# A change to a kernel

A Trainium2 kernel in Tile. Each change is traced through the code before it is run; then its result is given, and at the end why.

## The inputs

From the reference program:

~~~python
D_MODEL = 1024
BATCH = 1
SEQ = 256
DEPTH = 1
HEAD_DIM = 64
NSA_HEADS = D_MODEL // (2 * HEAD_DIM)
NSA_KV_GROUPS = max(1, NSA_HEADS // 4)
NSA_HPG = NSA_HEADS // NSA_KV_GROUPS
NSA_CMP_LEN = 32
NSA_CMP_STRIDE = 16
NSA_CMP_HID = 128
NSA_SEL_BLOCK = 64
NSA_SEL_TOP = 16
NSA_WINDOW = 512
NSA_Q_CHUNK = 64
MOBA_HEADS = D_MODEL // (2 * HEAD_DIM)
MOBA_BLOCK = 256
MOBA_TOP = 3
MOBA_Q_CHUNK = 32
N_EXPERTS = 32
TOP_K = 4
D_FF = 1024
SWIGLU_LIMIT = 7.0
SWIGLU_ALPHA = 1.702
MOE_BLOCK = 128
EPS = 1e-6
NEG = -1e30
FORCE_SCORE = 1e4
NSA_W = NSA_HEADS * HEAD_DIM
NSA_KV_W = NSA_KV_GROUPS * HEAD_DIM
MOBA_W = MOBA_HEADS * HEAD_DIM
MIX_W = NSA_W + MOBA_W
IN_WIDTHS = (NSA_W, NSA_KV_W, NSA_KV_W, NSA_KV_W, NSA_KV_W, NSA_KV_W, NSA_KV_W,
             3 * NSA_HEADS, MOBA_W, MOBA_W, MOBA_W)
IN_W = sum(IN_WIDTHS)
_gather_blocks = jax.vmap(jax.vmap(lambda blocks, idx: blocks[idx]))
DEPTH_2 = 2
N_META = 16
N_MIXERS = 2
SB_HEADS = 16
Q_BLOCK = 128
LRU_BLOCKS = 8
def setup_inputs(seed=0):
    out = dict(first_inputs(seed))
    for name, value in second_inputs(seed + 1).items():
        if name != "x":
            out[name + "_2"] = value
    return out
def setup_inputs(seed=0):
    import zlib
    import numpy as np
    out = dict(_drawn_inputs(seed))
    spreads = {}
    factors = {'ada_b': 2.932,
     'ln1_g': 8.0,
     'ln2_g': 4.435,
     'nsa_q_gain': 8.0,
     'nsa_k_gain': 8.0,
     'nsa_cmp_pos': 3.545,
     'moba_q_gain': 8.0,
     'moba_k_gain': 8.0,
     'router_b': 3.46,
     'exp_b1': 8.0,
     'exp_b2': 42.502,
     'norm_mix_2': 3.074,
     'lru_conv_b_2': 49.584,
     'lru_b_rg_2': 200.0,
     'lru_b_ig_2': 163.539,
     'norm_final_2': 23.533,
     'norm_mlp_2': 6.531}
    for name, (base, spread) in spreads.items():
        noise = np.random.default_rng([zlib.crc32(name.encode()), seed]).standard_normal(out[name].shape)
        drawn = base * np.exp(spread * noise) if base else spread * noise
        out[name] = jnp.asarray(drawn.astype(out[name].dtype))
    for name, factor in factors.items():
        out[name] = (out[name] * factor).astype(out[name].dtype)
    return out
~~~

## The kernel

This version passes the check below. Parts that the changes do not touch are left out, as marked.

~~~python
from contextlib import ExitStack
import numpy as np
import concourse.bass as bass
from concourse import mybir
F32 = mybir.dt.float32
F32R = mybir.dt.float32r
BF16 = mybir.dt.bfloat16
I32 = mybir.dt.int32
U32 = mybir.dt.uint32
AF = mybir.ActivationFunctionType
ALU = mybir.AluOpType
AX = mybir.AxisListType
# ... lines 13 to 16 left out
S = 256
META = 16
NT = META + S
N_EXP = 32
N_WIDE = 2
# ... lines 22 to 42 left out
    mm = np.zeros((128, 16))
# ... lines 44 to 101 left out
class Stream:
    def __init__(self, nc, raw, spl, depth, ahead, cut):
        self.nc, self.raw, self.spl = nc, raw, spl
        self.items, self.units, self.raws = [], [], []
        self.left, self.tiles, self.done = [], {}, {}
        self.base = self.n_load = self.n_split = self.n_get = self.n_raw = 0
        self.ahead, self.cut = ahead, cut
        self.limit = self.hold = None
        self.bufs = [(lambda: raw.tile([128, 2048], F32, name="wraw", tag="wraw"), None, -1)] * depth
    def widen(self, places, until):
        self.bufs = [(p, until, -1) for p in places] + self.bufs
        self.pump()
    def add(self, parts, units):
        i = len(self.items)
        self.left.append(len(units))
        if units == ["raw"]:
            self.raws.append(i)
        else:
            self.units += [(i, u) for u in units]
        self.items.append(parts)
# ... lines 122 to 167 left out
    def get_raw(self):
        i = self.raws[self.n_raw]
        self.n_raw += 1
        def used():
            self.left[i] = 0
            del self.tiles[i]
            self.pump()
        return self.tiles[i], used
def _v(pattern, **kw):
    return lambda t: t.rearrange(pattern, **kw)
# ... lines 178 to 189 left out
class Ker:
    def __init__(self, ctx, tc, A, coff, tap=None):
        self.ctx, self.tc, self.nc, self.A = ctx, tc, tc.nc, A
# ... lines 193 to 195 left out
    def pool(self, name, bufs=1, space=None, ctx=None):
        kw = {"space": space} if space is not None else {}
        return (ctx or self.ctx).enter_context(self.tc.tile_pool(name=name, bufs=bufs, **kw))
    def fill(self, n=1):
        for _ in range(n):
            if self.bg:
                self.bg.pop(0)()
    def at(self, n, f):
# ... lines 204 to 218 left out
        self.nc.scalar.copy(out=hi, in_=x)
        self.nc.vector.tensor_tensor(out=lo, in0=x, in1=hi.bitcast(F32), op=ALU.subtract)
    def mm3(self, o, wh, wl, xh, xl, first, last):
        mm = self.nc.tensor.matmul
        mm(o, lhsT=wh, rhs=xh, start=first, stop=False)
        mm(o, lhsT=wh, rhs=xl, start=False, stop=False)
        mm(o, lhsT=wl, rhs=xh, start=False, stop=last)
# ... lines 226 to 245 left out
        return self.arena.tile(shape, dt, name=name, tag="ar_" + tag)
    def widen(self, tags, until):
        self.st.widen([lambda t=t: self.ar(t, [128, 2048], F32, "wraw_" + t) for t in tags], until)
    def widen_split(self, until):
        st = self.st
        st.widen([lambda: st.spl.tile([128, 2048], F32, name="wraw_s", tag="wsp") for _ in range(5)], until)
    def setup(self):
        nc, A = self.nc, self.A
# ... lines 254 to 260 left out
        def c(name):
            o, n = self.koff[name]
            return self.cst[:, o:o + n]
# ... lines 264 to 273 left out
    def queue_pre(self):
        A, st = self.A, self.st
# ... lines 276 to 317 left out
        for c in range(2):
            cs = slice(c * 512, c * 512 + 512)
# ... lines 320 to 326 left out
    def ada(self, s, pool, tag):
        nc = self.nc
        st = {}
        def bank(name):
            return pool.tile([128, 512], F32, name=name, tag=tag, bufs=1)
        def part(q):
            def go():
                t, used = self.st.get_raw()
                if q == 0:
                    st["ps"] = bank("adap")
                ps = st["ps"][:, 0:256]
                for i in range(2):
                    c = self.cond[:, 2 * q + i:2 * q + i + 1].to_broadcast([128, 32])
                    for j in range(4):
                        o = i * 1024 + j * 256
                        nc.tensor.matmul(ps[32 * j:32 * j + 32], lhsT=c, rhs=t[:, o:o + 256], start=(q == i == 0),
                                         stop=(q == 3 and i == 1))
                used()
                if q == 3:
                    nc.vector.tensor_copy(out=self.acc[:, s % 2], in_=ps)
# ... lines 347 to 357 left out
        st = self.st
        for _ in range(n):
# ... lines 360 to 364 left out
        ps = self.ps_d.tile([128, 512], F32, name="dps", tag="dps")
# ... lines 366 to 374 left out
    def dense_v(self, xh, xl, evac):
        mm = self.nc.tensor.matmul
        ps = [self.ps_d.tile([128, 512], F32, name="dps", tag="dps") for _ in range(2)]
        for u in range(2):
            wh, wl = (x.rearrange("p (k m) -> p k m", k=4) for x in self.st.get())
            for k4 in range(4):
                k = 4 * u + k4
                for c in range(2):
                    cs = slice(c * 128, c * 128 + 128)
# ... lines 384 to 391 left out
    def pre(self):
        nc, A, tc = self.nc, self.A, self.tc
        h = self.h
        X = slice(META, NT)
        ident = self.c("ident")
        with ExitStack() as ctx:
# ... lines 398 to 431 left out
            s1, s0 = self.ada(1, pa, "tp"), self.ada(0, self.ps_m, "ot")
# ... lines 433 to 467 left out
    def mixer(self, H, L):
# ... lines 469 to 475 left out
        ident = self.c("ident")
        nop = lambda: None
# ... lines 478 to 501 left out
        def hid_part(i):
            def go():
                w1, used = self.st.get_raw()
                w1 = w1.rearrange("p (l h) -> p l h", l=16)
                ps = self.ps_m.tile([128, 512], F32, name="hid", tag="m")
                for l in range(16):
                    j = l % 4
                    nc.tensor.matmul(ps[32 * j:32 * j + 32, 0:128], lhsT=kc[i][:, l], rhs=w1[:, l], start=(l < 4),
                                     stop=(l >= 12))
                used()
                x = state["hid", i] = self.vvt[:, 256 + 128 * i:384 + 128 * i]
                nc.vector.tensor_copy(out=x, in_=ps[:, 0:128])
            return go
        def hid_turn(i):
            def go():
                ps = self.ps_m.tile([128, 512], F32, name="hid", tag="m")
                nc.tensor.matmul(ps[:, 0:32], lhsT=state["hid", i], rhs=sel, start=True, stop=True)
                hidden(i, ps)
# ... lines 520 to 540 left out
        kr = pp.tile([128, 4, 32], F32, name="kr")
# ... lines 542 to 565 left out
        def ev_norm(group, i, n):
            def evac(m, ps):
# ... lines 568 to 573 left out
                sg = state[group]
# ... lines 575 to 582 left out
        def scaled(group, i, gain):
            def go():
                t = zs[group][:, i]
                ps = self.ps_m.tile([128, 512], F32, name="hb", tag="m")
                nc.tensor.matmul(ps[:, 0:S], lhsT=self.spread[:, 2 * i:2 * i + 2].rearrange("p a b -> p (a b)"),
                                 rhs=state[group, "r"][:, 0], start=True, stop=True)
                nc.vector.scalar_tensor_tensor(out=t, in0=t, scalar=gain, in1=ps[:, 0:S], op0=ALU.mult, op1=ALU.mult)
# ... lines 590 to 628 left out
        cs = ptt[:, 1792:2048].rearrange("p (a b) -> p a b", a=16)
# ... lines 630 to 658 left out
        def attend(n, t, q, k, v, heads, g, first, last):
# ... lines 660 to 694 left out
            def turn():
                for a in range(2):
                    tp = (self.ps_m if a else pa).tile([128, 512], F32, name="tp", tag="m" if a else "tp")
                    for b in range(3):
                        nc.tensor.transpose(tp[:, b * 128:b * 128 + 128], p[:, a, b * 128:b * 128 + 128], ident)
                    if a:
                        nc.vector.tensor_copy(out=pt[:, a], in_=tp[:, 0:384])
                    else:
                        nc.scalar.copy(out=pt[:, a], in_=tp[:, 0:384])
# ... lines 704 to 716 left out
            return scores, soft, turn, values
        ats = []
        for t in range(4):
            hd2 = (t, t + 4)
            ats.append(attend(2 * t, t, qn[:, t], ksel, lambda a, b: vsw[:, b, 64 * a:64 * a + 64], hd2, gate(1, t), "c", False))
            ats.append(attend(2 * t + 1, t, qn[:, t], kwin, lambda a, b: vsw[:, b, 128 + 64 * a:192 + 64 * a], hd2, gate(2, t),
                              None, True))
        for t in range(4):
            ats.append(attend(8 + t, 4 + t, qm[:, t], kmo[:, t],
# ... lines 726 to 728 left out
        for i in range(n + 2):
            if i == 8:
                n_nsa = len(steps)
            if i >= 2:
                steps.append(ats[i - 2][2])
            if i < n:
                steps.append(ats[i][0])
# ... lines 736 to 740 left out
            steps.append(end)
        self.bg = [cvals, cscores, nop, csoft, nop, cturn] + steps[:n_nsa]
# ... lines 743 to 748 left out
        self.bg = [nop]
# ... lines 750 to 753 left out
        for i in range(2):
            self.dense_v(H, L, lambda c, ps, i=i: nc.scalar.copy(out=vm[:, c, i * 256:i * 256 + 256], in_=ps))
        while state.get("done", -1) < 3:
            self.fill()
        g1 = self.mod[:, 16:24]
        def w_out_half(t0, after):
            for u in range(4):
                wh, wl = (x.rearrange("p (k m) -> p k m", k=4) for x in self.st.get())
                for j in range(2):
                    m = 2 * u + j
                    ms = slice(j * 128, j * 128 + 128)
                    ps = self.ps_d.tile([128, 512], F32, name="dps", tag="dps")
                    for k in range(4):
# ... lines 767 to 770 left out
                        if k % 2:
                            self.fill()
# ... lines 773 to 777 left out
        self.fill(len(self.bg))
        self.side_to(0)
        self.b1a = self.ar("s6", [64, 2048], F32, "b1a")
        for j in range(2):
            nc.sync.dma_start(out=self.b1a[32 * j:32 * j + 32], in_=self.A["exp_b1"][0])
        self.b1 = self.ar("b1", [128, 2048], F32R, "b1")
        self.route_early()
        self.widen(("r0", "r1", "r2", "r3"), self.post_first)
        w_out_half(4, self.route_tile)
    def route_early(self):
        nc, A, pp, oc = self.nc, self.A, self.pp, self.oc
        ident = self.c("ident")
# ... lines 790 to 795 left out
        nc.vector.tensor_tensor(out=self.rwa, in0=rw, in1=a2.unsqueeze(2).to_broadcast([128, 8, 32]), op=ALU.mult)
# ... lines 797 to 802 left out
        self.before, self.onesb = cast("before", BF16, pp), cast("ones", BF16, pp)
# ... lines 804 to 810 left out
    def route_bias(self):
# ... lines 812 to 815 left out
        nc.vector.tensor_tensor(out=t, in0=rw, in1=self.mod[:, 24:32].unsqueeze(2).to_broadcast([128, 8, 32]), op=ALU.mult)
        u = self.xn[:, 0, 256:288]
        nc.vector.tensor_reduce(out=u, in_=t.rearrange("p k e -> p e k"), axis=AX.X, op=ALU.add)
        nc.vector.scalar_tensor_tensor(out=u[0:32], in0=self.c("ident")[0:32, 0:32], scalar=self.V("rb")[0:32], in1=u[0:32],
# ... lines 820 to 826 left out
    def route_tile(self, m):
# ... lines 828 to 837 left out
        def products():
            for c in range(2):
                ts = slice(c * 128, c * 128 + 128)
                nc.tensor.matmul(self.lt[:, 32 * c:32 * c + 32], lhsT=x[:, ts], rhs=self.rwa[:, m], start=(m == c == 0),
                                 stop=(m == 7 and c == 1))
            for c in range(2):
                nc.tensor.transpose(self.nat[c][m // 4][:, m % 4 * 128:m % 4 * 128 + 128], x[:, c * 128:c * 128 + 128],
                                    self.c("ident"))
            if m in (3, 6, 7):
                o, n = {3: (0, 512), 6: (0, 384), 7: (384, 128)}[m]
                for c in range(2):
                    nc.scalar.activation(out=self.xn[:, c, 512:512 + n], in_=self.nat[c][m // 4][:, o:o + n], func=AF.Square, scale=2.0 ** -5,
                                         accum_out=self.ms[:, c, m // 3:m // 3 + 1] if m < 7 else self.ms[:, c, 0:1])
        self.later(products, m == 7)
        if m == 4:
# ... lines 853 to 859 stand in the diff
        nc, A, tc, pp, oc = self.nc, self.A, self.tc, self.pp, self.oc
# ... lines 861 to 867 stand in the diff
        iota = self.c("iota")
        rn = self.rn = self.cp.tile([128, 3, 2], F32, name="rn")
        ms = pp.tile([128, 2], F32, name="mst")
        nc.vector.tensor_reduce(out=ms, in_=self.ms[:, :, 0:3], axis=AX.X, op=ALU.add)
        self.rsqrt(rn[:, 0], ms, rn[:, 1], rn[:, 2])
# ... lines 873 to 880 left out
        def rows(q, c, e):
            o = slice(q * 512, q * 512 + 512)
            r, hi, lo, x = rn[:, 0, c:c + 1], self.h2h[:, c, o], self.h2l[:, c, o], self.nat[c][q]
            if e is nc.scalar:
                e.activation(out=hi, in_=x, func=AF.Copy, scale=r)
            elif e is nc.vector:
                e.scalar_tensor_tensor(out=lo, in0=x, scalar=r, in1=hi.bitcast(F32), op0=ALU.mult, op1=ALU.subtract)
            else:
                nc.scalar.activation(out=xn[:, c, o], in_=x, func=AF.Copy, scale=r)
# ... lines 890 to 915 left out
        slot = self.slotp = pp.tile([128, 2, 32], F32, name="slot")
# ... lines 917 to 920 left out
        self.xs = {}
        pick, self.early = self.gather(0)
        pick()
        rows(0, 1, nc.vector)
        for _ in range(3):
            self.early.pop(0)()
        kr = pp.tile([32, 32], F32, name="keyr")
        kc = pp.tile([32, 4], F32, name="keyc")
        nc.vector.scalar_tensor_tensor(out=kr, in0=rk[0:32, 64:96], scalar=-64.0, in1=oc("keyrow")[0:32], op0=ALU.mult,
# ... lines 930 to 932 left out
        nc.vector.tensor_scalar(out=kr, in0=kr, scalar1=kc[:, 0:1], scalar2=None, op0=ALU.is_gt)
        nc.vector.tensor_reduce(out=kc[:, 1:2], in_=kr, axis=AX.X, op=ALU.add)
        P = self.P = mp.tile([32, 32], F32, name="P")
        nc.vector.tensor_scalar(out=P, in0=iota[0:32, 0:32], scalar1=kc[:, 1:2], scalar2=None, op0=ALU.is_equal)
        ids = self.ps_d.tile([128, 512], F32, name="ids", tag="dps")
        mm(ids[0:1, 0:32], lhsT=self.c("pcol")[0:32, 0:1], rhs=P, start=True, stop=True)
# ... lines 939 to 941 left out
        for c in range(2):
            nc.tensor.transpose(tp[0:32, c * 128:c * 128 + 128], slot[:, c], ident)
        sT = self.sT = self.k1[0:32]
        nc.vector.tensor_copy(out=sT[:, 0:256], in_=tp[0:32, 0:256])
        ps = self.ps_d.tile([128, 512], F32, name="slp", tag="dps")
        for c in range(2):
            mm(ps[:, c * 32:c * 32 + 32], lhsT=sT[:, c * 128:c * 128 + 128], rhs=P, start=True, stop=True)
# ... lines 949 to 955 left out
            nc.scalar.activation(out=self.g4[:, c], in_=mx[:, c, 0:4], func=AF.Exp, bias=sm[:, c:c + 1],
                                 accum_out=sm[:, 2 + c:3 + c])
        nc.vector.tensor_tensor(out=eq, in0=iota[:, 0:32].unsqueeze(1).to_broadcast([128, 8, 32]),
                                in1=ixf.rearrange("p c j -> p (c j)").unsqueeze(2).to_broadcast([128, 8, 32]), op=ALU.is_equal)
        self.P2 = mp.tile([128, 32], F32R, name="P2")
# ... lines 961 to 971 stand in the diff
        nc = self.nc
        r = pool.tile([128, 2], F32, name="gr")
        nc.vector.reciprocal(out=r, in_=self.sm[:, 2:4])
        g = pool.tile([128, 2, 4], F32, name="gn")
        nc.vector.tensor_tensor(out=g, in0=self.g4, in1=r.unsqueeze(2).to_broadcast([128, 2, 4]), op=ALU.mult)
        eg = pool.tile([128, 8, 32], F32, name="geq")
        nc.vector.tensor_tensor(out=eg, in0=self.eq, in1=g.rearrange("p c j -> p (c j)").unsqueeze(2).to_broadcast([128, 8, 32]),
# ... lines 979 to 983 left out
    def gates_t(self, G, ps):
        for c in range(2):
            self.nc.tensor.transpose(ps[0:32, c * 128:c * 128 + 128], G[:, c], self.c("ident"))
        return ps[0:32, 0:256]
    def gate_steps(self):
        nc, mp = self.nc, self.arena
        self.GT = mp.tile([32, S], F32, name="GT")
        self.SG = mp.tile([128, 512], F32R, name="SG")
        sg0 = self.ar("sg", [32, 512], F32, "sg0")
        gates = []
        def by_token():
            gates.append(self.gates(self.ep))
        def by_expert():
            g = self.gates_t(gates[0], self.pm.tile([128, 512], F32, name="gtt", tag="m"))
            nc.vector.tensor_copy(out=self.sT[:, 256:512], in_=g)
            nc.scalar.copy(out=self.GT, in_=g)
        def by_place():
            tq = self.pm.tile([128, 512], F32, name="slp", tag="m")
            nc.tensor.matmul(tq[0:32], lhsT=self.P, rhs=self.sT, start=True, stop=True)
            nc.gpsimd.tensor_copy(out=self.SG[64:128], in_=self.c("negsel")[64:128, 0:1].to_broadcast([64, 512]))
            nc.scalar.copy(out=self.SG[0:32], in_=tq[0:32])
            nc.vector.tensor_tensor(out=sg0, in0=tq[0:32], in1=self.SG[0:32].bitcast(F32), op=ALU.subtract)
            nc.scalar.copy(out=self.SG[32:64], in_=sg0)
        def bias2(m):
            def go():
                pb = self.pm.tile([128, 512], F32, name="pb", tag="m")
                nc.tensor.matmul(pb[:, 0:S], lhsT=self.b2[:, m * 128:m * 128 + 128], rhs=self.GT, start=True, stop=True)
                nc.vector.scalar_tensor_tensor(out=self.h[:, m, META:NT], in0=pb[:, 0:S], scalar=self.mod[:, 40 + m:41 + m],
# ... lines 1012 to 1018 stand in the diff
            ov = self.ov = mp.tile([32, S], F32, name="ov")
            nc.vector.tensor_scalar(out=ov, in0=self.sT[:, 0:256], scalar1=kc[:, 0:1], scalar2=None, op0=ALU.is_ge)
            nc.vector.tensor_reduce(out=kc[:, 1:2], in_=ov, axis=AX.X, op=ALU.add)
            self.nov = mp.tile([1, 1], I32, name="nov")
            self.over = kc
        def count():
            po = self.pm.tile([128, 512], F32, name="nov", tag="m")
            nc.tensor.matmul(po[0:1, 0:1], lhsT=self.over[:, 1:2], rhs=self.one[0:32], start=True, stop=True)
            nc.vector.tensor_copy(out=self.nov, in_=po[0:1, 0:1])
        nop = lambda: None
        return [nop, by_token, nop, by_expert, nop, by_place, beyond, nop, count], [bias2(m) for m in range(8)]
    def overflow(self):
        nc, A, tc = self.nc, self.A, self.tc
        h = self.h
        X = slice(META, NT)
        n = nc.values_load(self.nov[0:1, 0:1], min_val=0, max_val=1024, skip_runtime_bounds_check_because="a count of tokens")
        with tc.If(n > 0):
            ep, pm = self.ep, self.pm
# ... lines 1037 to 1039 left out
            for k in range(8):
                rb = pm.tile([128, 512], F32, name="ovt", tag="m")
                for c in range(2):
                    nc.tensor.transpose(rb[:, c * 128:c * 128 + 128], xr[:, c, k * 128:k * 128 + 128], self.c("ident"))
                nc.scalar.activation(out=h2[:, k], in_=rb[:, 0:S], func=AF.Identity, bias=self.mod[:, 24 + k:25 + k],
                                     scale=self.a2[:, k:k + 1])
            ovd = tc.dram_tile([32, S], F32, name="ovd")
            g = self.gates_t(self.gates(ep), pm.tile([128, 512], F32, name="ovt", tag="m"))
            nc.vector.tensor_tensor(out=self.ov, in0=self.ov, in1=g, op=ALU.mult)
            nc.sync.dma_start(out=ovd, in_=self.ov)
            with tc.For_i(0, N_EXP, 1) as e:
                wb = self.ar("s5", [128, 2048], F32, "ovb")
                gb, bb = wb[:, 1024:1024 + S], wb[:, 1536:1552]
                nc.sync.dma_start(out=gb, in_=ovd[bass.ds(e, 1), :].to_broadcast([128, S]))
                nc.sync.dma_start(out=bb, in_=A["exp_b1"][0, bass.ds(e, 1), :].rearrange("a (m p) -> p (a m)", p=128))
                act = self.ar("s6", [128, 8, S], F32, "ova")
                for m in range(8):
                    w = self.ar("s1", [128, 2, 8, 128], F32, "ovw")
                    for j in range(2):
                        o = j * 1024 + m * 128
                        nc.sync.dma_start(out=w[:, j], in_=A["exp_w1"][0, bass.ds(e, 1), :, o:o + 128]
                                          .rearrange("a (k p) n -> p (a k) n", p=128))
                    pu = self.pu.tile([128, 2, 512], F32, name="ovp", tag="y")
                    pu = [pu[:, j, 0:S] for j in range(2)]
                    for j in range(2):
                        for k in range(8):
                            nc.tensor.matmul(pu[j], lhsT=w[:, j, k], rhs=h2[:, k], start=(k == 0), stop=(k == 7))
                    gl = ep.tile([128, 2, S], F32, name="ovx", tag="S")
                    g, l = gl[:, 0], gl[:, 1]
                    nc.vector.tensor_scalar(out=g, in0=pu[0], scalar1=bb[:, m:m + 1], scalar2=7.0, op0=ALU.add, op1=ALU.min)
                    nc.vector.tensor_scalar(out=l, in0=pu[1], scalar1=bb[:, 8 + m:9 + m], scalar2=7.0, op0=ALU.add,
# ... lines 1071 to 1073 left out
                    nc.scalar.activation(out=g, in_=g, func=AF.Sigmoid, scale=1.702)
                    nc.vector.tensor_tensor(out=act[:, m], in0=l, in1=g, op=ALU.mult)
                for m in range(8):
                    w = self.ar("s1", [128, 8, 128], F32, "ovw2")
                    nc.sync.dma_start(out=w, in_=A["exp_w2"][0, bass.ds(e, 1), :, m * 128:m * 128 + 128]
                                      .rearrange("a (k p) n -> p (a k) n", p=128))
                    py = pm.tile([128, 512], F32, name="ovy", tag="m")[:, 0:S]
                    for k in range(8):
                        nc.tensor.matmul(py, lhsT=w[:, k], rhs=act[:, k], start=(k == 0), stop=(k == 7))
                    y = ep.tile([128, S], F32, name="ovo", tag="gj")
# ... lines 1084 to 1086 left out
    GROUPS = [[(0, 2, 64)], [(2, 4, 64)], [(6, 4, 64)], [(10, 2, 64), (30, 1, 128)], [(12, 4, 64)], [(16, 4, 64)],
              [(20, 2, 64), (31, 1, 128)], [(22, 4, 64)], [(26, 4, 64)]]
    def queue_moe(self):
        A, st = self.A, self.st
        st.hold = len(st.units)
        self.jobs = []
# ... lines 1093 to 1101 stand in the diff
                return slice(p, p + 1)
            if p not in regs:
# ... lines 1104 to 1123 stand in the diff
        with ExitStack() as ctx:
            self.ep = self.pool("ep", ctx=ctx)
            self.pu = self.pool("pu", 1, PSUM, ctx=ctx)
            self.pm = self.pool("pm", 2, PSUM, ctx=ctx)
            n = len(self.jobs)
            ctxs = {}
            self.b2 = self.ep.tile([32, 1024], F32, name="b2")
            nc.scalar.dma_start(out=self.b2, in_=self.A["exp_b2"][0])
            self.bg, bias2 = self.gate_steps()
            early = self.early
            self.gather_bank = lambda: self.pm.tile([128, 512], F32, name="gp", tag="m")
            for i in range(n + 1):
# ... lines 1136 to 1143 stand in the diff
                    self.mm1(self.jobs[i], c, tiles, early)
                    self.fill(len(self.bg))
                    first, second = self.act_steps(self.jobs[i], ctxs[i])
                    self.bg += first
                    if i == 0:
                        self.fill(2)
                out = []
                if i >= 1:
# ... lines 1152 to 1154 left out
                    out = self.mm2(self.jobs[i - 1], ctxs.pop(i - 1))
# ... lines 1156 to 1160 left out
            self.fill(len(self.bg))
            self.st.hold = None
            self.st.cut = "P"
            self.st.split_to(self.st.n_get + 2)
    def gather(self, gi):
        nc = self.nc
        runs, tot = [], 0
        for p0, J, s in self.GROUPS[gi]:
            runs.append((p0, J, s, slice(tot, tot + J * s)))
            tot += J * s
        slots = self.slotp
        if gi:
            sel = self.ep.tile([128, 2, 256], F32R, name="S", tag="S")
        else:
            sel = self.ar("sg", [128, 2, 128], F32R, "S0")
        xs = self.xs[gi] = self.ar(f"s{1 + gi % 2}", [128, 8, 256], F32, "xs")
        def pick():
            for c in range(2):
                for p0, J, s, r in runs:
                    nc.vector.tensor_tensor(out=sel[:, c, r].rearrange("p (j s) -> p j s", j=J),
                                            in0=slots[:, c, p0:p0 + J].unsqueeze(2).to_broadcast([128, J, s]),
                                            in1=self.c("iota")[:, 0:s].unsqueeze(1).to_broadcast([128, J, s]),
                                            op=ALU.is_equal)
        def tile(k):
            def go():
                g = self.gather_bank()[:, 0:tot]
                ks = slice(k * 128, k * 128 + 128)
                for i, x in enumerate((self.h2h, self.h2l)):
                    for c in range(2):
                        nc.tensor.matmul(g, lhsT=x[:, c, ks], rhs=sel[:, c, 0:tot], start=(i == c == 0), stop=(i == c == 1))
                nc.vector.tensor_scalar(out=xs[:, k, 0:tot], in0=g, scalar1=self.a2[:, k:k + 1],
# ... lines 1192 to 1288 stand in the diff
            y = self.pu.tile([128, 2, 512], F32, name="y", tag="y")
            yf = y.rearrange("p a b -> p (a b)")
# ... lines 1291 to 1307 stand in the diff
        for a, x in ((slice(0, 512), y[0]), (slice(512, 1024), y[1])) if job is self.jobs[-1] else ((slice(0, 1024), yf),):
            nc.scalar.activation(out=yh[:, a], in_=x, func=AF.Copy, scale=gs)
            nc.vector.scalar_tensor_tensor(out=yl[:, a], in0=x, scalar=gs, in1=yh[:, a].bitcast(F32), op0=ALU.mult,
                                           op1=ALU.subtract)
        st = c["st"]
        h = self.h
        def combine(q):
            def go():
                if job is self.jobs[-1] and q == 2:
                    ps = self.pu.tile([128, 2, 512], F32, name="cb", tag="y")[:, 0]
                else:
                    ps = self.pm.tile([128, 512], F32, name="cb", tag="m")
                for m2 in range(2):
                    m = 2 * q + m2
                    o = ps[:, m2 * 256:m2 * 256 + 256]
                    mm(o, lhsT=yh[:, m * 128:m * 128 + 128], rhs=st, start=True, stop=False)
                    mm(o, lhsT=yl[:, m * 128:m * 128 + 128], rhs=st, start=False, stop=True)
                for m2 in range(2):
                    m = 2 * q + m2
                    o = ps[:, m2 * 256:m2 * 256 + 256]
                    nc.vector.scalar_tensor_tensor(out=h[:, m, META:NT], in0=o, scalar=self.mod[:, 40 + m:41 + m],
                                                   in1=h[:, m, META:NT], op0=ALU.mult, op1=ALU.add)
            return go
        return [combine(q) for q in range(4)]
    def queue_post(self):
        A, st = self.A, self.st
        self.post_first = len(st.items)
# ... lines 1335 to 1355 left out
    def post(self):
        nc = self.nc
        A = self.A
        with ExitStack() as ctx:
            pc = self.pc = self.pool("post", ctx=ctx)
# ... lines 1361 to 1365 left out
    def norm_in(self, name, j, n, by_token=False):
        nc = self.nc
        hi = self.hi = self.pc.tile([128, 8, NT], F32R, name="hn_hi")
        lo = self.lo = self.pc.tile([128, 8, NT], F32R, name="hn_lo")
# ... lines 1370 to 1372 left out
        def norm(k, src, part=None):
            while pend:
                pend.pop(0)()
            if part != 1:
                g = self.V(name, 8 * j + k)
                nc.scalar.activation(out=hi[:, k, :n], in_=src, func=AF.Copy, scale=g)
                pend.append(lambda: nc.vector.scalar_tensor_tensor(
                    out=lo[:, k, :n], in0=src, scalar=g, in1=hi[:, k, :n].bitcast(F32), op0=ALU.mult, op1=ALU.subtract))
            if part == 0:
                pend.pop()()
# ... lines 1383 to 1385 left out
            else:
                sq = self.pc.tile([128, NT], F32, name="sq", tag="nsq", bufs=2)[:, :n]
# ... lines 1388 to 1391 left out
            if part == 1:
                if k < 2:
                    sums.append(sq)
# ... lines 1395 to 1400 left out
            elif k == 0:
                sums.append(sq)
                return
            else:
                acc = self.pc.tile([128, NT], F32, name="sq", tag="nsum", bufs=2)[:, :n]
                before = sums[0]
                pend.append(lambda: nc.vector.tensor_tensor(out=acc, in0=before, in1=sq, op=ALU.add))
                sums[0] = acc
                if k == 7:
                    while pend:
                        pend.pop(0)()
# ... lines 1412 to 1422 left out
    def factors(self, n, power):
        nc = self.nc
        rs = self.pc.tile([128, NT], F32, name="rs")[:, :n]
        nc.scalar.activation(out=rs, in_=self.ss[:, :n], func=AF.Ln, bias=self.eps)
        nc.scalar.activation(out=rs, in_=rs, func=AF.Exp, scale=power)
        return rs
    def dense(self, tiles, n, evac, start=None, x=None, at=(0, 5), hold=False, n0=0):
        hi, lo = x or (self.hi[:, :, n0:], self.lo[:, :, n0:])
        held = None
        if x:
            tiles = list(tiles)
            two = [([w.rearrange("p (k m) -> p k m", k=8) for w in self.st.get()],
                    self.ps_d.tile([128, 512], F32, name="dps", tag="dps")) for _ in range(2)]
            for ks in (range(6), range(6, 8)):
                for m, ((wh, wl), ps) in zip(tiles, two):
# ... lines 1438 to 1441 left out
            tiles = tiles[2:]
# ... lines 1443 to 1463 left out
        mm = self.nc.tensor.matmul
# ... lines 1465 to 1511 left out
    def sb_steps(self, t):
# ... lines 1513 to 1515 left out
        st = {}
        mm = nc.tensor.matmul
# ... lines 1518 to 1525 left out
            nc.tensor.transpose(tr[:, 0:128], vT[:, META:META + 128], self.c("ident"))
            nc.tensor.transpose(tr[:, 128:256], vT[:, META + 128:NT], self.c("ident"))
# ... lines 1528 to 1597 left out
        def sum_m():
            def sums(c):
                z = c[:, 0:NT]
                mm(z, lhsT=self.negtrim, rhs=st["hm"], start=True, stop=False)
                for a in range(2):
                    cs = slice(16 - 16 * a, 144 - 16 * a)
# ... lines 1604 to 1635 left out
    def post_layer0(self, h):
        nc = self.nc
        with ExitStack() as ctx:
# ... lines 1639 to 1643 left out
            pc, A = self.pc, self.A
# ... lines 1645 to 1685 left out
            first = [bank(self.ps_d, "dps")] * 2 + [bank(self.ps_o, t, bufs=1) for t in ("vtr", "sum")]
# ... lines 1687 to 1696 left out
            O, P = (lambda k: self.o_hi[:, k]), (lambda k: self.o_lo[:, k])
# ... lines 1698 to 1733 left out
    def post_layer1(self, h):
        nc = self.nc
        with ExitStack() as ctx:
            sp = self.pool("lru", ctx=ctx)
            cs = sp.tile([128, 8], F32, name="cs")
# ... lines 1739 to 1782 left out
                g2 = ps_g.tile([128, NT], F32, name="gi")
# ... lines 1784 to 1832 left out
        self.mlp(h, 1, META, S, last=True)
    def final(self, h, uh, ul, rs, sp, ctx):
# ... lines 1835 to 1837 left out
        def turn(c, k4):
            tr = self.ps_d.tile([128, 512], F32, name="ftr", tag="dps")
            for k in range(4):
                nc.tensor.transpose(tr[:, k * 128:k * 128 + 128], h[:, k4 * 4 + k, META + c * 128:META + c * 128 + 128],
                                    self.c("ident"))
            nc.vector.tensor_copy(out=hx[:, c, k4 * 512:k4 * 512 + 512], in_=tr)
        ps = [ps_f.tile([128, 512], F32, name=f"f{i}", bufs=1) for i in range(4)]
        mm = nc.tensor.matmul
        def products(k, w, c, n):
            cs, ns = slice(c * 128, c * 128 + 128), slice(n * 512, n * 512 + 512)
# ... lines 1848 to 1854 left out
        def half(c, n):
            ns = slice(n * 512, n * 512 + 512)
# ... lines 1857 to 1860 left out
        def finish(c):
# ... lines 1862 to 1867 left out
            for n in range(2):
                ns = slice(n * 512, n * 512 + 512)
# ... lines 1870 to 1878 left out
        ws = [self.st.get() for _ in range(4)]
# ... lines 1880 to 1885 left out
def build(ctx, tc, A, coff, tap=None, stages=("pre", "moe", "post")):
# ... lines 1887 to 1890 left out
        K.st = Stream(nc, K.pool("raw", 4), K.pool("spl", 5), 4, 4, "PPD")
# ... lines 1892 to 1904 left out
def kernel(**inputs):
# ... lines 1906 to 1914 left out
    arrays, A = {}, {}
    for name, a in list(inputs.items()) + [("keep", keep), ("once", once), ("vecs", vecs), ("x0", x0)]:
        a = np.ascontiguousarray(a)
        arrays[f"in_{name}"] = a
        A[name] = nc.dram_tensor(f"in_{name}", a.shape, mybir.dt.from_np(a.dtype), kind="ExternalInput").ap()
    A["out"] = nc.dram_tensor("out_0", (1, S, 1024), F32, kind="ExternalOutput").ap()
# ... lines 1921 to 1925 left out
~~~

## The check

Each version is built for the chip and then run in the instruction-level simulator with its race detector on. The run must end, and the outputs must be finite and agree with the reference within bounds. A version can fail by a data race, a semaphore race, a deadlock, NaN or inf, wrong values, a read of memory that it has not written, or a refusal by the build. The simulator fills memory that was never written with NaN and refuses most reads of bytes that still belong to an earlier tile. Tile gives a tile its slot at its first write; tiles of one tag take their slots in the order in which the code first writes them, while other ready work may be reordered; a deadlock over slots is found when the kernel is built. The race detector takes semaphore waits and drains, with what follows from them, as order. Queue order serves between TensorE's matmuls and transposes, except in the row-tile case below; on another engine it does not order a compute instruction's write after an earlier compute instruction's read, whatever the distance. It also counts as data races, when nothing orders them, two engines on one PSUM bank and 32-partition quadrant, reads included; two matmuls from different row tiles of one tiling mode into one bank and quadrant; and two Pool instructions in which different Q7 cores both read or both write the same 16 partitions, the cores being counted from each operand's start partition. A wait on an engine's compute instruction covers its earlier compute instructions. Most reads of SBUF or PSUM bytes last written under another tensor's name are refused, padding included.

## Change 1, to the kernel above

~~~diff
--- before.py
+++ after.py
@@ -853,7 +853,7 @@
             nc.scalar.copy(out=self.b1[0:64], in_=self.b1a)
             nc.gpsimd.tensor_copy(out=self.b1[64:128], in_=self.c("negsel")[64:128, 0:1].to_broadcast([64, 2048]))
             nc.gpsimd.tensor_tensor(out=self.b1[32:64], in0=self.b1a[32:64], in1=self.b1[32:64].bitcast(F32), op=ALU.subtract)
-            self.widen(("s6",), self.known - 8)
+            self.widen(("s6",), self.known)
         if m == 1:
             self.route_bias()
     def route(self):
@@ -861,7 +861,7 @@
         h = self.h
         X = slice(META, NT)
         ident = self.c("ident")
-        self.widen(("s0",), self.known)
+        self.widen(("s0",), self.known + 16)
         self.widen_split(self.post_first)
         mp = self.arena
         mm = nc.tensor.matmul
@@ -961,11 +961,9 @@
         self.e2 = mp.tile([128, 32], F32R, name="e2")
         for x in (self.P2, self.e2):
             nc.gpsimd.tensor_copy(out=x[64:128], in_=self.c("negsel")[64:128, 0:1].to_broadcast([64, 32]))
-        n = N_EXP - N_WIDE
         for j in range(2):
             js = slice(32 * j, 32 * j + 32)
-            nc.gpsimd.tensor_scalar(out=self.P2[js, 0:n], in0=P[:, 0:n], scalar1=0.5, scalar2=None, op0=ALU.mult)
-            nc.gpsimd.tensor_copy(out=self.P2[js, n:32], in_=P[:, n:32])
+            nc.gpsimd.tensor_copy(out=self.P2[js], in_=P)
             nc.gpsimd.tensor_copy(out=self.e2[js], in_=ident[js, js])
         self.st.limit = None
     def gates(self, pool):
@@ -1012,7 +1010,7 @@
                                                in1=self.h[:, m, META:NT], op0=ALU.mult, op1=ALU.add)
             return go
         def beyond():
-            kr = self.ep.tile([32, 32], F32, name="keyr")
+            kr = self.ep.tile([128, S], F32, name="gj", tag="gj")[0:32, 0:32]
             kc = self.ep.tile([32, 2], F32, name="keyc")
             nc.vector.tensor_tensor(out=kr, in0=self.P, in1=self.oc("caprow")[0:32], op=ALU.mult)
             nc.vector.tensor_reduce(out=kc[:, 0:1], in_=kr, axis=AX.X, op=ALU.add)
@@ -1093,9 +1091,9 @@
         for gi, runs in enumerate(self.GROUPS):
             o = 0
             for p0, n, s in runs:
-                for p in range(p0, p0 + n):
-                    self.jobs.append((p, s, gi, o))
-                    o += s
+                for p in range(p0, p0 + n, 128 // s):
+                    self.jobs.append((tuple(range(p, p + 128 // s)), gi, o))
+                    o += 128
         regs = {}
         def expert(p):
             if p < 2:
@@ -1104,20 +1102,22 @@
                 regs[p] = self.nc.values_load(self.ids[0:1, p:p + 1], engines=(ET.SP,), min_val=0, max_val=N_EXP - 1,
                                               skip_runtime_bounds_check_because="a place in a permutation")
             return bass.ds(regs[p], 1)
-        def add_w1(p):
+        def add_w1(ps):
             for k in range(8):
-                st.add([(lambda t: t, lambda p=p, k=k: A["exp_w1"][0, expert(p), k * 128:k * 128 + 128, :]
-                         .rearrange("a p n -> p (a n)"))], ["raw"])
-        def add_w2(p):
+                for p in ps:
+                    st.add([(lambda t: t, lambda p=p, k=k: A["exp_w1"][0, expert(p), k * 128:k * 128 + 128, :]
+                             .rearrange("a p n -> p (a n)"))], ["raw"])
+        def add_w2(ps):
             for k in range(4):
-                st.add([(_v("p (k n) -> p k n", k=2), lambda p=p, k=k: A["exp_w2"][0, expert(p), k * 256:k * 256 + 256, :]
-                         .rearrange("a (k p) n -> p (a k) n", p=128))], ["raw"])
+                for p in ps:
+                    st.add([(lambda t: t, lambda p=p, k=k: A["exp_w2"][0, expert(p), k * 256:k * 256 + 256, :]
+                             .rearrange("a (p k) n -> p (a k n)", k=2))], ["raw"])
         for i, j in enumerate(self.jobs):
             add_w1(j[0])
-            if i:
+            if i == 0:
+                self.known = st.limit = len(st.items)
+            else:
                 add_w2(self.jobs[i - 1][0])
-            if i == 1:
-                self.known = st.limit = len(st.items)
         add_w2(self.jobs[-1][0])
     def moe(self):
         nc, tc = self.nc, self.tc
@@ -1136,8 +1136,8 @@
                 if i < n:
                     c = ctxs[i] = {}
                     pick, tiles = None, []
-                    if i + 1 < n and self.jobs[i + 1][2] != self.jobs[i][2]:
-                        pick, tiles = self.gather(self.jobs[i + 1][2])
+                    if i + 1 < n and self.jobs[i + 1][1] != self.jobs[i][1]:
+                        pick, tiles = self.gather(self.jobs[i + 1][1])
                         pick()
                     if i > 1 and bias2:
                         self.at(0, bias2.pop(0))
@@ -1192,97 +1192,92 @@
                                         scalar2=self.mod[:, 24 + k:25 + k], op0=ALU.mult, op1=ALU.add)
             return go
         return pick, [tile(k) for k in range(8)]
+    def spread_slots(self, ps, table, tag):
+        x = self.ep.tile([128, 128], F32R, name=tag, tag=tag)
+        self.nc.gpsimd.tensor_copy(out=x.rearrange("p (j s) -> p j s", j=len(ps)),
+                                   in_=table[:, ps[0]:ps[0] + len(ps)].unsqueeze(2).to_broadcast([128, len(ps), 128 // len(ps)]))
+        return x
     def mm1(self, job, c, tiles, early):
         nc = self.nc
-        p, C, gi, o = job
-        us = c["u"] = [self.pu.tile([128, 2, 512], F32, name="u", tag=t) for t in ("a" if p else "y", "b")]
+        ps, gi, o = job
+        first = job is self.jobs[0]
+        us = c["u"] = [self.pu.tile([128, 2, 512], F32, name="u", tag=t) for t in ("y" if first else "a", "b")]
         u = [us[n // 2][:, n % 2] for n in range(4)]
         mm = nc.tensor.matmul
         xs = self.xs[gi]
-        for q in range(4):
-            for _ in range(3 if q == 0 else 2):
+        C = 128 // len(ps)
+        pk = self.spread_slots(ps, self.P2, "pk")
+        for k in range(8):
+            for _ in range(2 if k else 1):
                 if early:
                     early.pop(0)()
-            ws = [self.st.get_raw() for _ in range(2)]
+            ws = [self.st.get_raw() for _ in ps]
             for n in range(4):
                 ns = slice(n * 512, n * 512 + 512)
                 for j, (w, _) in enumerate(ws):
-                    k = 2 * q + j
-                    if C == 64:
-                        mm(u[n][64 * j:64 * j + 64], lhsT=xs[:, k, o:o + 64], rhs=w[:, ns], start=(q == 0), stop=(q == 3))
-                    else:
-                        mm(u[n], lhsT=xs[:, k, o:o + 128], rhs=w[:, ns], start=(k == 0), stop=(k == 7))
-                if q == 1:
-                    mm(u[n], lhsT=self.P2[:, p:p + 1].to_broadcast([128, 128]), rhs=self.b1[:, ns], start=False, stop=False)
-                self.fill()
+                    js = slice(j * C, j * C + C)
+                    mm(u[n][js], lhsT=xs[:, k, o + j * C:o + j * C + C], rhs=w[:, ns], start=(k == 0), stop=(k == 7))
+                if k == 2:
+                    mm(u[n], lhsT=pk, rhs=self.b1[:, ns], start=False, stop=False)
+                if len(ps) == 1 or n % 2:
+                    self.fill()
             for _, used in ws:
                 used()
-            for _ in range(2):
-                if tiles:
-                    tiles.pop(0)()
+            if tiles:
+                tiles.pop(0)()
     def act_steps(self, job, c):
         nc = self.nc
-        p, C, gi, o = job
+        ps, gi, o = job
         ep = self.ep
         us = c["u"]
-        u = [us[n // 2][:, n % 2] for n in range(4)]
         gl = self.ar("s5", [128, 2, 1024], F32, "gl")
         g, l = gl[:, 0], gl[:, 1]
         sg = self.ar("sg", [128, 1024], F32, "sg")
-        R = slice(0, C)
-        def fold(*ns):
-            def go():
-                os = [(g, l)[n // 2][R, (n % 2) * 512:(n % 2) * 512 + 512] for n in ns]
-                for n, o in zip(ns, os):
-                    nc.scalar.copy(out=o, in_=u[n][64:128])
-                for n, o in zip(ns, os):
-                    nc.vector.tensor_tensor(out=o, in0=u[n][R], in1=o, op=ALU.add)
-            return go
-        def clamp():
-            gs, ls = (g[R], l[R]) if C == 64 else [x.rearrange("p a b -> p (a b)") for x in us]
-            nc.vector.tensor_scalar(out=g[R], in0=gs, scalar1=7.0, scalar2=None, op0=ALU.min)
-            nc.scalar.activation(out=sg[R], in_=g[R], func=AF.Sigmoid, scale=1.702)
-            nc.vector.tensor_scalar(out=l[R], in0=ls, scalar1=7.0, scalar2=-7.0, op0=ALU.min, op1=ALU.max)
+        C = 128 // len(ps)
+        gs, ls = [x.rearrange("p a b -> p (a b)") for x in us]
+        def low():
+            nc.vector.tensor_scalar(out=l, in0=ls, scalar1=7.0, scalar2=-7.0, op0=ALU.min, op1=ALU.max)
+        def high():
+            nc.vector.tensor_scalar(out=g, in0=gs, scalar1=7.0, scalar2=None, op0=ALU.min)
+            nc.scalar.activation(out=sg, in_=g, func=AF.Sigmoid, scale=1.702)
         def mul1():
-            nc.vector.scalar_tensor_tensor(out=l[R], in0=l[R], scalar=1.0, in1=g[R], op0=ALU.add, op1=ALU.mult)
+            nc.vector.scalar_tensor_tensor(out=l, in0=l, scalar=1.0, in1=g, op0=ALU.add, op1=ALU.mult)
         def mul2():
-            nc.vector.tensor_tensor(out=l[R], in0=l[R], in1=sg[R], op=ALU.mult)
+            nc.vector.tensor_tensor(out=l, in0=l, in1=sg, op=ALU.mult)
+        def places():
+            c["pe"] = self.spread_slots(ps, self.e2, "pe")
         def slots():
-            ps = self.pm.tile([128, 512], F32, name="sb", tag="m")
-            nc.tensor.matmul(ps, lhsT=self.e2[:, p:p + 1].to_broadcast([128, 128]), rhs=self.SG, start=True, stop=True)
+            t = self.pm.tile([128, 512], F32, name="sb", tag="m")
+            nc.tensor.matmul(t, lhsT=c["pe"], rhs=self.SG, start=True, stop=True)
             st = c["st"] = ep.tile([128, S], F32R, name="st", tag="st", bufs=2)
             pc = self.c("pcol")
-            nc.vector.tensor_scalar(out=st, in0=ps[:, 0:S], scalar1=pc[:, 1:2] if C == 64 else pc[:, 0:1], scalar2=None,
+            nc.vector.tensor_scalar(out=st, in0=t[:, 0:S], scalar1=pc[:, 1:2] if C == 64 else pc[:, 0:1], scalar2=None,
                                     op0=ALU.is_equal)
             gs = c["gs"] = ep.tile([128, 1], F32, name="gs", tag="gs", bufs=2)
             junk = ep.tile([128, S], F32, name="gj", tag="gj")
-            nc.vector.tensor_tensor_reduce(out=junk, in0=st.bitcast(F32), in1=ps[:, S:512], scale=1.0, scalar=0.0,
+            nc.vector.tensor_tensor_reduce(out=junk, in0=st.bitcast(F32), in1=t[:, S:512], scale=1.0, scalar=0.0,
                                            op0=ALU.mult, op1=ALU.add, accum_out=gs)
         def turn(q):
             def go():
                 if q == 0:
                     c["at"] = self.ar("b1" if job is self.jobs[-1] else "s6", [128, 8, 128], F32, "at")
-                n = 8 if C == 64 else 4
                 t = self.pm.tile([128, 512], F32, name="at_ps", tag="m")
-                for k in range(n):
-                    kk = q * n + k
-                    nc.tensor.transpose(t[:, k * C:k * C + C], l[R, kk * 128:kk * 128 + 128], self.c("ident")[R, R])
-                tv = t.rearrange("p (k s) -> p k s", k=n)
-                nc.scalar.copy(out=c["at"][:, q * n:q * n + n, 0:C], in_=tv)
+                for k in range(4):
+                    kk = q * 4 + k
+                    nc.tensor.transpose(t[:, k * 128:k * 128 + 128], l.rearrange("s (q p k) -> s q k p", p=128, k=2)[:, kk // 2, kk % 2], self.c("ident"))
+                nc.scalar.copy(out=c["at"][:, q * 4:q * 4 + 4], in_=t.rearrange("p (k s) -> p k s", k=4))
             return go
         nop = lambda: None
-        if C == 64:
-            if job is self.jobs[-1]:
-                def act():
-                    for f in (fold(0, 1), fold(2, 3), clamp, mul1, mul2):
-                        f()
-                return [act, nop, slots, nop, turn(0)], []
-            return ([fold(2, 3), fold(0, 1)] if p == 0 else [fold(0), fold(1), fold(2), fold(3)]) + [clamp, mul1, mul2], [nop, nop, slots, nop, turn(0)]
-        return [clamp, nop, mul1, mul2], [nop, nop, slots, nop, turn(0), turn(1)]
+        start = [low, high] if job is self.jobs[0] else [high, low]
+        if job is self.jobs[-1]:
+            def act():
+                for f in start + [mul1, mul2]:
+                    f()
+            return [act, places, slots, nop, turn(0), turn(1)], []
+        return start + [mul1, mul2], [nop, places, slots, nop, turn(0), turn(1)]
     def mm2(self, job, c):
         nc = self.nc
-        p, C, gi, o = job
-        ep = self.ep
+        ps, gi, o = job
         if job is self.jobs[-1]:
             y = [self.pu.tile([128, 2, 512], F32, name="y", tag=t)[:, 0] for t in "ab"]
         else:
@@ -1291,17 +1286,18 @@
             y = y[:, 0], y[:, 1]
         at = c["at"]
         mm = nc.tensor.matmul
+        C = 128 // len(ps)
         for q in range(4):
-            w, used = self.st.get_raw()
-            for n in range(2):
-                for j in range(2):
-                    k, ws = 2 * q + j, slice(j * 1024 + n * 512, j * 1024 + n * 512 + 512)
-                    if C == 64:
-                        mm(y[n][64 * j:64 * j + 64], lhsT=at[:, k, 0:64], rhs=w[:, ws], start=(q == 0), stop=(q == 3))
-                    else:
-                        mm(y[n], lhsT=at[:, k, 0:128], rhs=w[:, ws], start=(k == 0), stop=(k == 7))
+            ws = [self.st.get_raw() for _ in ps]
+            for k2 in range(2):
+                for n in range(2):
+                    k, cs = 2 * q + k2, slice(k2 * 1024 + n * 512, k2 * 1024 + n * 512 + 512)
+                    for j, (w, _) in enumerate(ws):
+                        js = slice(j * C, j * C + C)
+                        mm(y[n][js], lhsT=at[:, k, js], rhs=w[:, cs], start=(k == 0), stop=(k == 7))
                 self.fill()
-            used()
+            for _, used in ws:
+                used()
         yy = self.ar("s0", [128, 2, 1024], F32R, "y")
         yh, yl = yy[:, 0], yy[:, 1]
         gs = c["gs"]
~~~

### Trace

**Step 1. The hunks in order.**
- `widen(("s6",), self.known)`: the item index below which raw loads may be placed in `s6`.
- `widen(("s0",), self.known + 16)`: the same for `s0`.
- `P2`: every place gets weight 1.0, where narrow places had 0.5.
- `beyond`: `kr` moves from its own tag to tag `gj`, sliced `[0:32, 0:32]`.
- `queue_moe`: a job is now `(places, gi, o)`; `known` moves to after job 0's w1; w1 and w2 items interleave by place; w2 gets a new row layout.
- `moe`: the index of `gi` becomes 1.
- `spread_slots`: a new Pool copy into tags `pk` and `pe`, each `[128,128]` F32R.
- `mm1`: two experts in two column tiles, with a spread bias operand.
- `act_steps`: folds are gone, all 128 rows are used, transposes read with a stride.
- `mm2`: two experts by column halves.

**Step 2. Do jobs, offsets and stream order agree?** Group 0, `(0, 2, 64)`, gives one job `((0,1),0,0)`. Group 1 gives `((2,3),1,0)` and `((4,5),1,128)`. Group 3 gives `((10,11),3,0)` and `((30,),3,128)`. The last is `((28,29),8,128)`, and there are 17 jobs. `gather` places runs at 0,64,128,..., so `xs[:, k, o + j*C:...]` is place `ps[j]`. Items are w1(job 0): 16, w1(job 1): 16, w2(job 0): 8, and so on, k outer and p inner. `mm1` takes `[get_raw() for _ in ps]` per k, and `mm2` does so per q after `mm1` of the next job. The order matches, also for the wide jobs (8 and 4 items each).

**Step 3. Can raw loads in `s6` or `s0` outlive their use?** With B the base of the expert items, `known` is B+16. `s6` holds only items of job 0's w1, all read in `mm1(0)`. The next writer of `s6` is `at` in `turn(0)` of job 0, in `second`, which `act_steps` builds only after `mm1(0)`. `s0` may hold items below B+32, the last of which is read in `mm1(1)`. `yy` takes `s0` at the end of `mm2(0)`, later in code order. `st.limit` at B+16 keeps loads that need `ids` behind `self.st.limit = None`; places 0 and 1 take the branch `if p < 2`, with static slices. `pump` itself is left out. No cycle shows in the printed lines.

**Step 4. Is `xs` ready, and does `S0` leave tag `sg` before `sg0`?** `route` pops three early tiles. The new counts are 1 at k=0, 2 at k=1 and 2 at k=2, so 4, 6 and 8 tiles exist when k=0, 1 and 2 read theirs. `by_place`, the sixth background step, writes `sg0`. A pair fills twice per k, so the sixth fill is at k=2, n=3. The last reads of `S0` are issued at the start of k=2. The order is right, with little to spare. The remaining gate steps fit in the 16 fills.

**Step 5. PSUM flags.** At k=0 `u[n][0:64]` and `u[n][64:128]` each start. The Trainium skill's PSUM page says `first_mm` clears the bank only on the quadrants written, so one half does not clear the other. Both have started before the bias at k=2, which adds over all 128 partitions. The operands all span 128 input rows, so these are column tiles and not row tiles; the skill allows different column tiles in one bank at disjoint partitions. `mm2` has the same pattern.

**Step 6. Banks `a`, `b`, `y`.** Job 0 uses `y` and `b`; `fill(2)` issues `low` and `high`, which read both. Job 1 then writes `a` and `b`, and `mm2(0)` writes `y`. In a middle trip `mm2(i-1)` has eight fills, enough to issue `high` and `low` before `mm1(i+1)` rewrites `a` and `b`. For the last job `act` runs all four before `mm2` takes `a` and `b`. `gl` in `s5` is last read by `turn(1)`, drained by `self.fill(len(self.bg))` before the next clamp. `at` of job i is written in `mm1(i+1)`, after `mm2(i-1)` read its own; the last goes to `b1`, whose bias reads are past.

**Step 7. Is the bias right with 1.0?** Formerly two k-halves were folded, each with half a bias. Now each row holds one expert's full sum. `pk` column m is `P2[:, ps[m // 64]]`, so it adds that expert's hi and lo rows once. The `negsel` rows are copied as before; their values are left out.

**Step 8. Does the w2 layout match the transpose?** The load puts row `256*q + 2*p + k2` in partition p at columns `k2*1024` on. The transpose of kk takes columns from `"s (q p k) -> s q k p"` at `kk // 2`, `kk % 2`: feature `256*q + 2*p + kk % 2`. `mm2` pairs `at[:, 2*q + k2]` with `w[:, k2*1024...]`. They agree. The PE input steps two fp32 elements along the row and the output stays contiguous; that affects speed only.

**Step 9. Slots and combine.** `pe` gives row m the slots of place `ps[m // 64]`. The old fold-by-`st` used both halves of `y` with `pc[:, 1:2]`, so that column must repeat every 64 rows. It now picks each expert's slot within its half, and `gs` is per row. `combine` sums all 128 rows.

**Step 10. `kr` in `gj`.** Both uses are `[128, S]` F32. `beyond` writes 32×32 and reads only that. `junk` comes later in `slots` and is written whole. Ordinary slot release orders them.

**Step 11. The new Pool copies.** `pk` and `pe` are SBUF to SBUF, legal for Pool, written as F32R for a matmul. They read `P2` and `e2`, whose rows 32:64 and 64:128 were written by Pool instructions starting at 32 and 64, hence by other cores. The GPSIMD page demands a completion wait there; it is a tracked write-then-read, so Tile emits it. `pk` is rewritten only after PE's read at k=2 of the previous job.

Do different cores touch the same 16 partitions unordered? `SG[64:128]` is copied from `negsel` by cores 0–3, while `pk` uses cores 4–7 there. `e2[32:64]` follows the last `P2` copy, so the first `pk`'s wait for `P2` does not cover it. The bytes differ in each pair: `negsel` against `P2`, `SG` or `e2` against `pk`. As accesses to the same memory these do not meet. If the rule ignored addresses they would, so this doubt is not fully closed.

**Step 12. Space.** `pk` and `pe` add 1024 bytes per partition and `keyr` gives back 128; the total cannot be formed.

**Step 13. Weighing.** No value, order or slot fault was found. The riskiest new access is the Pool read in `spread_slots` of `P2` and `e2`; its dependency closes at `in_=table[:, ps[0]:ps[0] + len(ps)]`, a tracked read of those tiles. A pass is forecast, with a Pool core race as the main alternative.

Verdict before the run: it passes the check (chance of passing: 66 in 100).

### Result

The version passed the check. It also gave the right result on a Trainium2 chip.

## Why change 1 passed

A near version deadlocked:

~~~text
DeadlockException: Deadlock detected!
Tile pk_2774 (needed by I-2775, InstTensorCopy from kernel.py::1197) is waiting for a slot of tag 'pk' (without tag= or offset=, a tile's tag is its name) of pool 'ep' (bufs=1); all of that tag's slots are held by pk_2579.
Tile gp_2461 (needed by I-2462, InstMatmult from kernel.py::1190) is waiting for a slot of tag 'm' of pool 'pm' (bufs=2); all of that tag's slots are held by gp_2455, slp_2445.
Tile sg0_2351 (needed by I-2449, InstTensorTensor from kernel.py::1003) is waiting for a slot of tag 'ar_sg' of pool 'arena' (bufs=1); all of that tag's slots are held by S0_2274.
[cut]
~~~

From that version to this one:

~~~diff
--- before.py
+++ after.py
@@ -1209,6 +1209,7 @@
         pk = self.spread_slots(ps, self.P2, "pk")
         for k in range(8):
-            if early:
-                early.pop(0)()
+            for _ in range(2 if k else 1):
+                if early:
+                    early.pop(0)()
             ws = [self.st.get_raw() for _ in ps]
             for n in range(4):
~~~

The riskiest place is job 0, where `by_place` writes `sg0` into tag `ar_sg`, still held by `S0`. `S0` is freed only after the last early gather has read it.

`route` popped three of eight gathers, leaving five. `for _ in range(2 if k else 1):` issues 1, 2 and 2 of them at k = 0, 1 and 2. A pair fills at n = 1 and 3, so `by_place`, sixth in the list, runs at k = 2, n = 3, after all five.

The near version popped one per k. Only tiles 3 to 5 were out when `sg0` came; tiles 6 and 7, popped at k = 3 and 4, still needed `S0`. The message shows this: `sg0_2351` waits for `S0_2274`, and `gp_2461` for tag `m`, held by `gp_2455` and `slp_2445`. `slp` stays held because the blocked `sg0` subtraction reads it. By id spacing, `gp_2461` is likely early tile 6 and `gp_2455` a tile of the next group's gather popped at the end of k = 2, its evacuation likely behind `sg0` on VectorE. The `pk` wait is likely a consequence.

The deciding rule, from the message and the stated slot order: the next tile of a one-slot tag waits for the previous tile's last reader, which must not itself wait on it. The near version gave no program for a chip.

The trace in hindsight. Step 4 decided it: its counts 4, 6, 8 and the sixth fill at k=2, n=3 recount correctly.

Step 10's "Both uses are `[128, S]` F32" is short by one: `overflow` also takes `name="ovo", tag="gj"`, of the same shape.

Step 11's "If the rule ignored addresses they would" treats as open what the check states: it counts partitions, not bytes. The result shows no Pool race reported here; what orders those pairs is not shown.

Step 13's "riskiest new access is the Pool read in `spread_slots`" passes over the slot order of step 4, where the near version broke.

Steps 3, 6, 7 and 9 rest partly on left-out lines (`pump`, the placing of `second`, `negsel`, `pcol`); the pass agrees with them.

To carry over. When a loop is re-cut and background steps are spread over its trips, recount on which trip the last reader of a one-slot tile is issued and on which trip the background step first writes the next tile of that tag.
